# A change to a kernel

A Trainium2 kernel in Tile for eight cores. Each change is traced through the code before it is run; then its result is given, and at the end why.

## The inputs

From the reference program:

~~~python
D_MODEL = 1024
BATCH = 1
SEQ = 256
DEPTH = 1
POOL_WINDOWS = (2, 4, 8, 16)
POOL_GROUPS = 4
POOL_GROUP_DIM = 128
POOL_WIDTH = POOL_GROUPS * POOL_GROUP_DIM
SB_HEADS = 8
SB_HEAD_DIM = 64
SB_WIDTH = SB_HEADS * SB_HEAD_DIM
Q_BLOCK = 128
IN_COLS = POOL_WIDTH + 3 * SB_WIDTH + 2 * D_MODEL
N_EXPERTS = 32
TOP_K = 4
D_EXPERT = D_MODEL
SWIGLU_LIMIT = 7.0
SWIGLU_ALPHA = 1.702
EXPERT_BLOCK = 256
EPS = 1e-6
kernel_name = "hybrid_pool_stickbreaking_moe_block"
_drawn_inputs = setup_float32
def setup_float32(seed: int = 0) -> dict:
    key = jax.random.key(0)
    ks = jax.random.split(key, 20)
    f32 = jnp.float32
    nrm = lambda k, shape, fan_in: jax.random.normal(k, shape, f32) * (fan_in ** -0.5)
    L = DEPTH
    return {
        "x": jax.random.normal(ks[0], (BATCH, SEQ, D_MODEL), f32),
        "norm1_g": 1.0 + 0.05 * jax.random.normal(ks[1], (L, D_MODEL), f32),
        "w_in": nrm(ks[2], (L, D_MODEL, IN_COLS), D_MODEL),
        "q_norm_g": 1.0 + 0.05 * jax.random.normal(ks[3], (L, SB_HEAD_DIM), f32),
        "k_norm_g": 1.0 + 0.05 * jax.random.normal(ks[4], (L, SB_HEAD_DIM), f32),
        "w_pool_grp": nrm(ks[5], (L, POOL_GROUPS, POOL_GROUP_DIM, POOL_GROUP_DIM), POOL_GROUP_DIM),
        "pool_scale": 1.0 + 0.1 * jax.random.normal(ks[6], (L, POOL_WIDTH), f32),
        "w_pool_up": nrm(ks[7], (L, POOL_WIDTH, D_MODEL), POOL_WIDTH),
        "w_attn_up": nrm(ks[8], (L, SB_WIDTH, D_MODEL), SB_WIDTH),
        "w_out": nrm(ks[9], (L, D_MODEL, D_MODEL), D_MODEL),
        "norm2_g": 1.0 + 0.05 * jax.random.normal(ks[10], (L, D_MODEL), f32),
        "w_router": nrm(ks[11], (L, D_MODEL, N_EXPERTS), D_MODEL),
        "b_router": 0.01 * jax.random.normal(ks[12], (L, N_EXPERTS), f32),
        "w_gate_up": nrm(ks[13], (L, N_EXPERTS, D_MODEL, 2 * D_EXPERT), D_MODEL),
        "b_gate_up": 0.01 * jax.random.normal(ks[14], (L, N_EXPERTS, 2 * D_EXPERT), f32),
        "w_down": nrm(ks[15], (L, N_EXPERTS, D_EXPERT, D_MODEL), D_EXPERT),
        "b_down": 0.01 * jax.random.normal(ks[16], (L, N_EXPERTS, D_MODEL), f32),
    }
def setup_float32(seed=0):
    import zlib
    import numpy as np
    out = dict(_drawn_inputs(seed))
    spreads = {}
    factors = {'b_router': 3.474, 'b_gate_up': 8.0, 'b_down': 8.0, 'q_norm_g': 3.04}
    for name, (base, spread) in spreads.items():
        noise = np.random.default_rng([zlib.crc32(name.encode()), seed]).standard_normal(out[name].shape)
        drawn = base * np.exp(spread * noise) if base else spread * noise
        out[name] = __import__('jax').numpy.asarray(drawn.astype(out[name].dtype))
    for name, factor in factors.items():
        out[name] = (out[name] * factor).astype(out[name].dtype)
    return out
def setup_inputs():
    return {k: jnp.asarray(v).astype(jnp.bfloat16) for k, v in setup_float32(0).items()}
~~~

## The kernel

This version passes the check below. Parts that the changes do not touch are left out, as marked.

~~~python
import numpy as np
import concourse.bass as bass
from concourse import mybir
BF = mybir.dt.bfloat16
F16 = mybir.dt.float16
F32 = mybir.dt.float32
ALU = mybir.AluOpType
ACT = mybir.ActivationFunctionType
AX = mybir.AxisListType
GROUPS = [list(range(8))]
EPS = 1e-6
CAP = 64
DEPTH = 3
RING = 28
def input_shard_spec():
    ax = ("core_a", "core_b", "hbm")
    return {
        "w_pool_up": (None, None, ax),
        "w_attn_up": (None, None, ax),
        "w_out": (None, None, ax),
        "w_router": (None, ax, None),
        "w_gate_up": (None, ax, None, None),
        "b_gate_up": (None, ax, None),
        "w_down": (None, ax, None, None),
        "b_down": (None, ax, None),
    }
def kernel(tc, ins, outs):
    nc = tc.nc
    out = outs[0]
    SYNC = mybir.DependencyInfo(mybir.DependencyClass.Sync, mybir.DependencyReason.DATA)
    NOSYNC = mybir.DependencyInfo(mybir.DependencyClass.NoSync, mybir.DependencyReason.DATA)
# ... lines 32 to 35 left out
    core_tab = nc.inline_tensor(core_np, name="core_tab")
    with (
        tc.sbuf_pool(name="const", bufs=1) as cp,
        tc.sbuf_pool(name="ring", bufs=RING) as rp,
        tc.sbuf_pool(name="keep", bufs=1) as sp,
        tc.psum_pool(name="pm", bufs=8) as pm,
    ):
        t_cm = tc.sbuf_pool(name="early", bufs=1)
        tp = t_cm.__enter__()
        def ps(name, shape=(128, 512), dt=F32):
            return pm.tile(list(shape), dt, name=name, tag="m")
        nc.scalar.preload_act_table_set("natural_log_exp_and_others")
        pid = nc.sync.partition_id()
        vpid = nc.vector.partition_id()
        apid = nc.scalar.partition_id()
        x_sb = tp.tile([128, 2, 1024], BF, name="x_sb")
        for j in range(2):
            nc.sync.dma_start(out=x_sb[:, j, :], in_=ins["x"][0, j * 128:(j + 1) * 128, :])
        w_in = ins["w_in"]
        w_p = tp.tile([128, 8, 4, 64], BF, name="w_p")
        w_g = tp.tile([128, 8, 2, 128], BF, name="w_g")
        for m in range(4):
            nc.sync.dma_start(out=w_p[:, :, m, :], in_=w_in[0, :, bass.ds(pid * 64 + m * 512, 64)].rearrange("(k p) f -> p k f", p=128))
        for m in range(2):
            nc.sync.dma_start(out=w_g[:, :, m, :], in_=w_in[0, :, bass.ds(pid * 128 + 2048 + m * 1024, 128)].rearrange("(k p) f -> p k f", p=128))
        wgrp = tp.tile([128, 4, 128], BF, name="wgrp")
        nc.sync.dma_start(out=wgrp[:], in_=ins["w_pool_grp"][0].rearrange("g c d -> (g c) d").rearrange("(p k) d -> p k d", k=4))
        wpu = tp.tile([128, 4, 128], BF, name="wpu")
        nc.sync.dma_start(out=wpu[:], in_=ins["w_pool_up"][0].rearrange("(k p) f -> p k f", p=128))
        wau = tp.tile([128, 4, 128], BF, name="wau")
        nc.sync.dma_start(out=wau[:], in_=ins["w_attn_up"][0].rearrange("(p k) f -> p k f", k=4))
        wout = tp.tile([128, 8, 128], BF, name="wout")
        nc.sync.dma_start(out=wout[:], in_=ins["w_out"][0].rearrange("(p k) f -> p k f", k=8))
        va = sp.tile([128, 128], BF, name="va")
        vb = sp.tile([128, 128], BF, name="vb")
        nc.vector.memset(va[:], 0.0)
        nc.vector.memset(vb[:], 0.0)
        core_c = cp.tile([128, 2], F32, name="core_c")
        nc.scalar.dma_start(out=core_c[:], in_=core_tab[bass.ds(apid, 1), :, :].rearrange("a p c -> (a p) c"))
        nc.scalar.dma_start(out=va[0:8, :], in_=ins["norm1_g"][0].rearrange("(k p) -> k p", p=128))
        nc.scalar.dma_start(out=va[8:9, 0:64], in_=ins["q_norm_g"][:, :])
        nc.scalar.dma_start(out=va[9:10, 0:64], in_=ins["k_norm_g"][:, :])
        issued = []
        def piece(src, shape, name, depth=DEPTH):
            t = rp.tile(shape, BF, name=name, tag="w")
            ins_ = nc.sync.dma_start(out=t[:], in_=src)
            if len(issued) >= depth:
                tc.add_manual_dep(ins_.ins, issued[-depth].ins.name, SYNC, reason="depth")
            issued.append(ins_)
            return t
        wgu = {}
        for e in range(4):
            for k in range(8):
                wgu[e, k] = piece(ins["w_gate_up"][0, e, k * 128:(k + 1) * 128, :], [128, 2048], f"wgu{e}_{k}")
        wdn = {}
        down_order = [(c, e) for c in (0, 1) for e in range(4)] + [(2, 0), (2, 1), (3, 0), (3, 1), (2, 2), (2, 3), (3, 2), (3, 3)]
        ahead = 0
        for c, e in down_order:
            src = ins["w_down"][0, e, :, c * 256:(c + 1) * 256].rearrange("(k p) f -> p k f", p=128)
            cuts = {(2, 3): (0, 4, 8), (3, 2): (0, 4, 8), (3, 3): (0, 4, 6, 8)}.get((c, e), (0, 8))
            for k0, k1 in zip(cuts, cuts[1:]):
                if (c, e) == (2, 3) or (c == 3 and e > 1):
                    ahead += 1
                t = piece(src[:, k0:k1, :], [128, k1 - k0, 256], f"wdn{c}_{e}_{k0}", depth=DEPTH + ahead)
                for k in range(k0, k1):
                    wdn[c, e, k] = t[:, k - k0, :]
        ones = cp.tile([128, 128], F32, name="ones")
        nc.vector.memset(ones[:], 1.0)
        ident = cp.tile([128, 128], F32, name="ident")
        nc.gpsimd.affine_select(out=ident[:], in_=ones[:], pattern=[[1, 128]], compare_op=ALU.is_equal, fill=0.0, base=0, channel_multiplier=-1)
        id16 = cp.tile([128, 128], F16, name="id16")
        nc.vector.tensor_copy(id16[:], ident[:])
        idbf = cp.tile([128, 128], BF, name="idbf")
        nc.vector.tensor_copy(idbf[:], ident[:])
        epsc = cp.tile([128, 1], F32, name="epsc")
        nc.vector.memset(epsc[:], EPS)
        on16 = cp.tile([128, 128], F16, name="on16")
        nc.vector.memset(on16[:], 1.0)
        onbf = cp.tile([1, 128], BF, name="onbf")
        nc.vector.memset(onbf[:], 1.0)
        tr16 = cp.tile([128, 128], F16, name="tr16")
        nc.gpsimd.affine_select(out=tr16[:], in_=on16[:], pattern=[[1, 128]], compare_op=ALU.is_gt, fill=0.0, base=0, channel_multiplier=-1)
        ts16 = cp.tile([128, 128], F16, name="ts16")
        nc.gpsimd.affine_select(out=ts16[:], in_=on16[:], pattern=[[-1, 128]], compare_op=ALU.is_gt, fill=0.0, base=0, channel_multiplier=1)
        zbf = cp.tile([128, 128], BF, name="zbf")
        nc.vector.memset(zbf[:], 0.0)
        ngm = cp.tile([128, 128], BF, name="ngm")
        nc.gpsimd.affine_select(out=ngm[:], in_=zbf[:], pattern=[[1, 128]], compare_op=ALU.is_gt, fill=-1e30, base=0, channel_multiplier=-1)
        iotc = cp.tile([128, CAP], F32, name="iotc")
        nc.gpsimd.iota(iotc[:], pattern=[[1, CAP]], base=-4096, channel_multiplier=0, allow_small_or_imprecise_dtypes=True)
        iot4 = cp.tile([128, 4, CAP], F32, name="iot4")
        nc.gpsimd.iota(iot4[:, 0:3, :], pattern=[[0, 3], [1, CAP]], base=-4096, channel_multiplier=0, allow_small_or_imprecise_dtypes=True)
        nc.gpsimd.iota(iot4[:, 3, :].rearrange("p (b a m) -> p b a m", b=2, m=2), pattern=[[2, 2], [4, 16], [1, 2]], base=-4096, channel_multiplier=0, allow_small_or_imprecise_dtypes=True)
        diff = tp.tile([128, 2, 256], F32, name="diff")
        nc.gpsimd.iota(diff[:], pattern=[[-128, 2], [1, 256]], base=0, channel_multiplier=-1, allow_small_or_imprecise_dtypes=True)
        cnt = tp.tile([128, 256], F32, name="cnt")
        nc.gpsimd.iota(cnt[:], pattern=[[1, 256]], base=1, channel_multiplier=0, allow_small_or_imprecise_dtypes=True)
        mw = tp.tile([128, 2, 256], F32, name="mw")
        mw16 = tp.tile([128, 2, 256], F16, name="mw16")
# ... lines 135 to 144 left out
        wr = tp.tile([128, 32], BF, name="wr")
        nc.gpsimd.dma_start(out=wr[:], in_=ins["w_router"][0])
        br = sp.tile([1, 32], BF, name="br")
        nc.gpsimd.dma_start(out=br[:], in_=ins["b_router"][:, :])
        bdn = sp.tile([4, 1024], BF, name="bdn")
# ... lines 150 to 152 left out
        vta = cp.tile([128, 16], F32, name="vta")
        nc.vector.tensor_copy(vta[:], ps_va[:, 0:16])
        self32 = cp.tile([128, 16], F32, name="self32")
        nc.vector.tensor_reduce(out=self32[:], in_=ident[:].rearrange("p (r a) -> p a r", a=16), axis=AX.X, op=ALU.add)
        selr = cp.tile([128, 16], BF, name="selr")
        nc.vector.tensor_copy(selr[:], self32[:])
        iop = cp.tile([128, 1], F32, name="iop")
        nc.gpsimd.iota(iop[:], pattern=[[0, 1]], base=0, channel_multiplier=1, allow_small_or_imprecise_dtypes=True)
        own = cp.tile([128, 1], F32, name="own")
# ... lines 162 to 165 left out
        ss = tp.tile([128, 2], F32, name="ss")
        rs1 = tp.tile([128, 2], F32, name="rs1")
        hn = tp.tile([128, 2, 1024], F16, name="hn")
# ... lines 169 to 174 left out
        hT = tp.tile([128, 8, 256], F16, name="hT")
        for h in range(2):
# ... lines 177 to 181 left out
            for k4 in range(4):
                k = h * 4 + k4
                if k4 % 2:
                    nc.scalar.activation(hT[:, k, :], pt[:, k4, :], ACT.Copy, scale=vta[:, k:k + 1])
                else:
                    nc.vector.tensor_scalar(hT[:, k, :], pt[:, k4, :], vta[:, k:k + 1], None, op0=ALU.mult)
        def allgather(dst, src, pat, stream="ag", **sizes):
            with tc.collective(replica_groups=GROUPS, shared_outs=[dst], sems=1, stream=stream) as cc:
                (recv,) = cc.sems
                inc = cc.remote_dma_broadcast_einops(dst, src, remote_sem=recv, repeat=pat, sizes=sizes or None)
                cc.wait_inc(recv, inc, acquire=[dst])
                return cc.last_trigger
        last = []
        def pe(mm):
            if last:
                tc.add_manual_dep(mm.ins, last[0].ins.name, NOSYNC, reason="order")
            last[:] = [mm]
        ps_p4 = ps("ps_p4", [128, 2, 4, 64])
        for j in range(2):
            for k in range(8):
                nc.tensor.matmul(ps_p4[:, j, :, :], hT[:, k, j * 128:(j + 1) * 128], w_p[:, k, :, :], start=(k == 0), stop=(k == 7))
        qsq = tp.tile([128, 2, 2, 64], F32, name="qsq")
        nc.scalar.activation(qsq[:], ps_p4[:, :, 1:3, :], ACT.Square)
        uv = tp.tile([128, 2, 2, 64], F16, name="uv")
        nc.vector.tensor_copy(uv[:], ps_p4[:, :, 0::3, :])
        qr = tp.tile([128, 2, 2], F32, name="qr")
        nc.vector.tensor_reduce(out=qr[:], in_=qsq[:], axis=AX.X, op=ALU.add)
        nc.scalar.activation(qr[:], qr[:], ACT.Ln, bias=epsc[:], scale=1.0 / 64)
        nc.scalar.activation(qr[:], qr[:], ACT.Exp, scale=-0.5)
        qn = tp.tile([128, 2, 2, 64], F16, name="qn")
        nc.vector.tensor_tensor(qn[:], ps_p4[:, :, 1:3, :], qr[:].unsqueeze(3).broadcast_to([128, 2, 2, 64]), op=ALU.mult)
        ps_d = ps("ps_d", [64, 256])
        nc.tensor.matmul(ps_d[:, 0:128], uv[:, 0, 0, :], mw16[:, 0, 0:128], start=True, stop=True)
        nc.tensor.matmul(ps_d[:, 128:256], uv[:, 0, 0, :], mw16[:, 0, 128:256], start=True, stop=False)
        nc.tensor.matmul(ps_d[:, 128:256], uv[:, 1, 0, :], mw16[:, 1, 128:256], start=False, stop=True)
        dT = tp.tile([64, 256], F16, name="dT")
        nc.scalar.activation(dT[:], ps_d[:], ACT.Copy, scale=-1.0)
        dA = tp.tile([128, 4, 256], F16, name="dA")
        allgather(dA[:], dT[:], "R (a k) f -> S (R a) k f", k=4)
        sg = tp.tile([128, 2, 256], F32, name="sg")
        ps_g = ps("ps_g", [128, 2, 256])
        def gate(s):
            for k in range(8):
                pe(nc.tensor.matmul(ps_g[:, s, :], w_g[:, k, s, :], hT[:, k, :], start=(k == 0), stop=(k == 7)))
        ps_vb = ps("ps_vb", [128, 128], BF)
        nc.tensor.transpose(ps_vb[:], vb[:], idbf[:])
        vt = cp.tile([128, 96], F32, name="vt")
        nc.vector.tensor_copy(vt[:], ps_vb[:, 0:96])
        g2own = cp.tile([128, 1], F32, name="g2own")
        nc.vector.tensor_copy(g2own[:], vt[:, bass.ds(vpid, 1)])
        ps_t = ps("ps_t", [64, 2, 256], F16)
        for m in range(2):
            for j in range(2):
                pe(nc.tensor.transpose(ps_t[:, m, j * 128:(j + 1) * 128], qn[:, j, m, :], id16[:]))
        qk = tp.tile([64, 2, 256], F16, name="qk")
        nc.scalar.activation(qk[:, 0, :], ps_t[:, 0, :], ACT.Copy, scale=vta[0:64, 8:9])
        nc.vector.tensor_scalar(qk[:, 1, :], ps_t[:, 1, :], vta[0:64, 9:10], None, op0=ALU.mult)
        ps_z = ps("ps_z", [128, 384])
        pe(nc.tensor.matmul(ps_z[:, 0:128], qk[:, 1, 0:128], qk[:, 0, 0:128], start=True, stop=False))
        pe(nc.tensor.matmul(ps_z[:, 0:128], idbf[:], ngm[:], start=False, stop=True))
        pe(nc.tensor.matmul(ps_z[:, 128:256], qk[:, 1, 0:128], qk[:, 0, 128:256], start=True, stop=True))
        pe(nc.tensor.matmul(ps_z[:, 256:384], qk[:, 1, 128:256], qk[:, 0, 128:256], start=True, stop=False))
        pe(nc.tensor.matmul(ps_z[:, 256:384], idbf[:], ngm[:], start=False, stop=True))
        mixT = tp.tile([128, 4, 256], F16, name="mixT")
        ps_m = [ps(f"ps_m{g}", [128, 256]) for g in range(4)]
        for k in range(4):
            for g in range(4):
                pe(nc.tensor.matmul(ps_m[g][:], wgrp[32 * g:32 * g + 32, k, :], dA[32 * g:32 * g + 32, k, :], start=(k == 0), stop=(k == 3)))
        gate(0)
        za = tp.tile([128, 384], F32, name="za")
        nc.scalar.activation(za[:], ps_z[:], ACT.Abs, scale=0.125)
        nc.scalar.activation(za[:], za[:], ACT.Exp, scale=-1.0)
        nc.scalar.activation(za[:], za[:], ACT.Ln, bias=1.0)
        zp = tp.tile([128, 384], F32, name="zp")
        nc.vector.tensor_scalar(zp[:], ps_z[:], 0.125, 0.0, op0=ALU.mult, op1=ALU.max)
        lb = tp.tile([128, 384], F32, name="lb")
        nc.vector.tensor_scalar(lb[:], ps_z[:], 0.125, 0.0, op0=ALU.mult, op1=ALU.min)
        l1 = tp.tile([128, 384], F16, name="l1")
        nc.vector.scalar_tensor_tensor(l1[:], zp[:], 60000.0, za[:], op0=ALU.min, op1=ALU.add)
        nc.vector.tensor_tensor(lb[:], lb[:], za[:], op=ALU.subtract)
        ps_r = ps("ps_r", [128, 384])
        pe(nc.tensor.matmul(ps_r[:, 0:128], ts16[:], l1[:, 0:128], start=True, stop=True))
        pe(nc.tensor.matmul(ps_r[:, 256:384], ts16[:], l1[:, 256:384], start=True, stop=True))
        pe(nc.tensor.matmul(ps_r[:, 128:256], ts16[:], l1[:, 128:256], start=True, stop=False))
        pe(nc.tensor.matmul(ps_r[:, 128:256], on16[:], l1[:, 256:384], start=False, stop=True))
        le = nc.vector.tensor_tensor(lb[:], lb[:], ps_r[:], op=ALU.subtract)
        aT = tp.tile([128, 384], F16, name="aT")
        ae = nc.scalar.activation(aT[:], lb[:], ACT.Exp)
        ps_a = ps("ps_a", [64, 256])
        pe(nc.tensor.matmul(ps_a[:, 0:128], uv[:, 0, 1, :], aT[:, 0:128], start=True, stop=True))
        pe(nc.tensor.matmul(ps_a[:, 128:256], uv[:, 0, 1, :], aT[:, 128:256], start=True, stop=False))
        pe(nc.tensor.matmul(ps_a[:, 128:256], uv[:, 1, 1, :], aT[:, 256:384], start=False, stop=True))
        at = tp.tile([64, 256], F16, name="at")
        ac = nc.scalar.copy(at[:], ps_a[:])
        gate(1)
        atA = tp.tile([128, 4, 256], F16, name="atA")
        allgather(atA[:], at[:], "R (a k) f -> S (R a) k f", k=4)
        for g in range(4):
            mx = nc.vector.tensor_scalar(mixT[:, g, :], ps_m[g][:], vt[:, 8 + g:9 + g], None, op0=ALU.mult)
            tc.add_manual_dep(mx.ins, le.ins.name, NOSYNC, reason="order")
        for s in range(2):
            mi = nc.vector.tensor_scalar(sg[:, s, :], ps_g[:, s, :], -1.0, 80.0, op0=ALU.mult, op1=ALU.min)
            tc.add_manual_dep(mi.ins, le.ins.name, NOSYNC, reason="order")
            si = nc.scalar.activation(sg[:, s, :], sg[:, s, :], ACT.Exp)
            tc.add_manual_dep(si.ins, ac.ins.name, NOSYNC, reason="order")
            nc.scalar.activation(sg[:, s, :], sg[:, s, :], ACT.Ln, bias=1.0)
            nc.scalar.activation(sg[:, s, :], sg[:, s, :], ACT.Exp, scale=-1.0)
        ps_po = ps("ps_po", [128, 256])
        for g in range(4):
            pe(nc.tensor.matmul(ps_po[:], wpu[:, g, :], mixT[:, g, :], start=(g == 0), stop=(g == 3)))
        t1 = tp.tile([128, 256], F32, name="t1")
        nc.vector.tensor_tensor(t1[:], sg[:, 0, :], ps_po[:], op=ALU.mult)
        ps_ao = ps("ps_ao", [128, 256])
        for k in range(4):
            pe(nc.tensor.matmul(ps_ao[:], wau[:, k, :], atA[:, k, :], start=(k == 0), stop=(k == 3)))
        t2 = tp.tile([128, 256], F32, name="t2")
        nc.vector.tensor_tensor(t2[:], sg[:, 1, :], ps_ao[:], op=ALU.mult)
        mg = tp.tile([128, 256], F16, name="mg")
        nc.vector.tensor_tensor(mg[:], t1[:], t2[:], op=ALU.add)
        mgA = tp.tile([128, 8, 256], F16, name="mgA")
        allgather(mgA[:], mg[:], "R (a k) f -> S (R a) k f", k=8)
        xc = tp.tile([128, 2, 128], BF, name="xc")
        nc.vector.tensor_copy(xc[:], x_sb[:, :, bass.ds(vpid * 128, 128)])
        wrf = tp.tile([128, 32], F32, name="wrf")
        nc.vector.tensor_scalar(wrf[:], wr[:], g2own[:], None, op0=ALU.mult)
        ps_xt = ps("ps_xt", [128, 256])
        for j in range(2):
            nc.tensor.matmul(ps_xt[:, j * 128:(j + 1) * 128], xc[:, j, :], idbf[:], start=(j == 0), stop=False, skip_group_check=True)
        for s in range(8):
            nc.tensor.matmul(ps_xt[:], wout[:, s, :], mgA[:, s, :], start=False, stop=(s == 7), skip_group_check=True)
        ps_x1 = ps("ps_x1", [128, 2, 128])
        for j in range(2):
            nc.tensor.matmul(ps_x1[:, j, :], idbf[:], xc[:, j, :], start=True, stop=False)
            for s in range(8):
                nc.tensor.matmul(ps_x1[:, j, :], mgA[:, s, j * 128:(j + 1) * 128], wout[:, s, :], start=False, stop=(s == 7))
        x1g = tp.tile([128, 256], F32, name="x1g")
        x1s = tp.tile([128, 256], F32, name="x1s")
# ... lines 319 to 324 left out
        pk = tp.tile([128, 194], F32, name="pk")
        nc.scalar.copy(pk[:, 0:128].bitcast(BF), ps_x1[:].rearrange("p j c -> p (j c)"))
        nc.vector.tensor_copy(pk[:, 128:194], ps_lp[:].rearrange("p j c -> p (j c)"))
        pkA = sp.tile([128, 8, 194], F32, name="pkA")
        allgather(pkA[:], pk[:], "R p f -> S p R f")
        ps_br = ps("ps_br", [128, 32])
        nc.tensor.matmul(ps_br[:], onbf[:], br[:], start=True, stop=True)
        brB = tp.tile([128, 32], F32, name="brB")
        nc.vector.tensor_copy(brB[:], ps_br[:])
        ls = tp.tile([128, 2, 33], F32, name="ls")
        nc.vector.tensor_reduce(out=ls[:].rearrange("p j c -> p (j c)"), in_=pkA[:, :, 128:194].rearrange("p s f -> p f s"), axis=AX.X, op=ALU.add)
        rs2 = sp.tile([128, 2], F32, name="rs2")
        nc.scalar.activation(rs2[:], ls[:, :, 32], ACT.Ln, bias=epsc[:], scale=1.0 / 1024)
        nc.scalar.activation(rs2[:], rs2[:], ACT.Exp, scale=-0.5)
        lg = tp.tile([128, 2, 32], F32, name="lg")
        t8 = tp.tile([128, 2, 8], F32, name="t8")
        nm = tp.tile([128, 2], F32, name="nm")
        ex = sp.tile([128, 2, 32], F32, name="ex")
        mk = sp.tile([128, 2, 32], F32, name="mk")
        sm = sp.tile([128, 2], F32, name="sm")
# ... lines 345 to 351 left out
        mk16 = sp.tile([128, 2, 32], F16, name="mk16")
        m4 = tp.tile([128, 2, 4], F32, name="m4")
        m416 = tp.tile([128, 2, 4], F16, name="m416")
# ... lines 355 to 360 left out
        px = sp.tile([128, 2, 4], F32, name="px")
        nc.vector.scalar_tensor_tensor(px[:], m4[:], -4096.0, ps_p[:], op0=ALU.mult, op1=ALU.add)
        h2 = sp.tile([128, 2, 1024], F16, name="h2")
# ... lines 364 to 371 left out
        P = tp.tile([128, 2, 4, CAP], F16, name="P")
        for j in range(2):
            nc.vector.tensor_tensor(P[:, j, :, :], iot4[:], px[:, j, :].unsqueeze(2).broadcast_to([128, 4, CAP]), op=ALU.is_equal)
        xg = sp.tile([128, 8, 4 * CAP], F16, name="xg")
# ... lines 376 to 386 left out
        nmax = sp.tile([1, 1], F32, name="nmax")
        nc.vector.tensor_reduce(out=nmax[:], in_=ps_n[0:1, :], axis=AX.X, op=ALU.max)
        ngt = sp.tile([1, 3], F32, name="ngt")
        for r in range(3):
            nc.vector.tensor_scalar(ngt[:, r:r + 1], nmax[:], float(CAP * (r + 1)), None, op0=ALU.is_gt)
        nrf = sp.tile([1, 1], F32, name="nrf")
        nc.vector.tensor_reduce(out=nrf[:], in_=ngt[:], axis=AX.X, op=ALU.add)
        nri = sp.tile([1, 1], mybir.dt.int32, name="nri")
        nc.vector.tensor_copy(nri[:], nrf[:])
        base = sp.tile([128, 2, 1024], BF, name="base")
# ... lines 397 to 401 left out
        g4 = sp.tile([128, 2, 4], F32, name="g4")
# ... lines 403 to 405 left out
        g416 = sp.tile([128, 2, 4], F16, name="g416")
        nc.vector.tensor_copy(g416[:], g4[:])
        SG = tp.tile([128, 2, 4, CAP], F16, name="SG")
# ... lines 409 to 414 left out
        sgt = sp.tile([128, 2, 256], F16, name="sgt")
# ... lines 416 to 419 left out
        gT = sp.tile([4, 256], F16, name="gT")
# ... lines 421 to 424 left out
        def swiglu(b, pg, a):
            G = mp.tile([128, 8, CAP], F32, name="G", bufs=2)
            S = mp.tile([128, 8, CAP], F32, name="S", bufs=2)
            L = mp.tile([128, 8, CAP], F32, name="L", bufs=2)
            nc.vector.tensor_tensor(G[:], pg[0], b[:, 0:8].unsqueeze(2).broadcast_to([128, 8, CAP]), op=ALU.add)
            nc.vector.tensor_scalar(G[:], G[:], 7.0, None, op0=ALU.min)
            nc.scalar.activation(S[:], G[:], ACT.Sigmoid, scale=1.702)
            nc.vector.tensor_tensor(L[:], pg[1], b[:, 8:16].unsqueeze(2).broadcast_to([128, 8, CAP]), op=ALU.add)
            nc.vector.tensor_scalar(L[:], L[:], 7.0, -7.0, op0=ALU.min, op1=ALU.max)
            nc.vector.tensor_tensor(S[:], S[:], G[:], op=ALU.mult)
            nc.vector.scalar_tensor_tensor(a[:].rearrange("p j c -> p (j c)"), L[:].rearrange("p j c -> p (j c)"), 1.0, S[:].rearrange("p j c -> p (j c)"), op0=ALU.add, op1=ALU.mult)
        def overflow():
# ... lines 437 to 439 left out
            with tc.If(nr > 0):
                ext = mp.tile([128, 2, 1024], F32, name="ext")
                nc.vector.memset(ext[:], 0.0)
                wt = mp.tile([128, 2048], BF, name="wt")
                P2 = mp.tile([128, 2, CAP], F16, name="P2")
                SG2 = mp.tile([128, 2, CAP], F16, name="SG2")
                xg2 = mp.tile([128, 8, CAP], F16, name="xg2")
                xgk = mp.tile([128, CAP], F16, name="xgk")
                gu2 = mp.tile([128, 16, CAP], F32, name="gu2")
                bb = mp.tile([128, 16], F32, name="bb")
                sgt2 = mp.tile([64, 256], F16, name="sgt2")
                act2 = mp.tile([128, 8, CAP], F16, name="act2")
                yx = mp.tile([64, 256], BF, name="yx")
                pg = [ps(f"ph{h}", [128, 8, CAP]) for h in range(2)]
                ps_x = ps("ps_x", [128, 256])
                ps_y = ps("ps_y", [64, 256])
                ps_t2 = ps("ps_t2", [64, 256], F16)
                with tc.For_i(0, nr):
                    nc.vector.tensor_scalar(px[:], px[:], float(CAP), None, op0=ALU.subtract)
                    with tc.For_i(0, 4) as e:
# ... lines 460 to 479 left out
                        for c in range(4):
# ... lines 481 to 485 left out
                            for j in range(2):
                                nc.tensor.matmul(ps_x[:], sgt2[:, j * 128:(j + 1) * 128], yx[:], start=True, stop=True)
                                blk = ext[:, j, c * 256:(c + 1) * 256]
                                nc.vector.tensor_tensor(blk, blk, ps_x[:], op=ALU.add)
                nc.vector.tensor_tensor(base[:], base[:], ext[:], op=ALU.add)
        def all_slots():
            nc.vector.tensor_copy(mk16[:], mk[:])
            ps_pa = ps("ps_pa", [128, 2, 32])
            nc.tensor.matmul(ps_pa[:, 0, :], tr16[:], mk16[:, 0, :], start=True, stop=True)
            nc.tensor.matmul(ps_pa[:, 1, :], on16[:], mk16[:, 0, :], start=True, stop=False)
            nc.tensor.matmul(ps_pa[:, 1, :], tr16[:], mk16[:, 1, :], start=False, stop=True)
            pxa = mp.tile([128, 2, 32], F32, name="pxa")
            nc.vector.scalar_tensor_tensor(pxa[:], mk[:], -4096.0, ps_pa[:], op0=ALU.mult, op1=ALU.add)
            ga = mp.tile([128, 2, 32], F32, name="ga")
            for j in range(2):
                nc.vector.tensor_scalar(ga[:, j, :], ex[:, j, :], sm[:, j:j + 1], None, op0=ALU.mult)
            shp = [128, 8, CAP]
            for e in (2, 3):
                sga[e] = mp.tile([128, 2, 8, CAP], F16, name=f"sga{e}", tag=f"sy{e}")
                for j in range(2):
                    t = sga[e][:, j, :, :]
                    nc.vector.tensor_tensor(t, iotc[:].unsqueeze(1).broadcast_to(shp), pxa[:, j, e::4].unsqueeze(2).broadcast_to(shp), op=ALU.is_equal)
                    nc.gpsimd.tensor_tensor(t, t, ga[:, j, e::4].unsqueeze(2).broadcast_to(shp), op=ALU.mult)
        def all_scatter(e):
            ps_s = ps(f"ps_s{e}", [128, 4, 256], F16)
            for k in range(4):
                for j in range(2):
                    pe(nc.tensor.transpose(ps_s[:, k, j * 128:(j + 1) * 128], sga[e][:, j, :, k::4].rearrange("p r a -> p (r a)"), id16[:]))
            sgta[e] = mp.tile([128, 4, 256], F16, name=f"sgta{e}")
            nc.scalar.copy(sgta[e][:], ps_s[:])
        act = {}
        sga = {}
        sgta = {}
        for e in range(4):
# ... lines 520 to 524 left out
            act[e] = sp.tile([128, 8, CAP], F16, name=f"act{e}")
            if e == 0:
                overflow()
            swiglu(vt[:, 32 + 16 * e:48 + 16 * e], [t[:] for t in pg], act[e])
            if e == 1:
                all_slots()
        last.clear()
        def warm(t, n):
            for i in range(n):
                pe(nc.tensor.matmul(t[:], idbf[:], base[:, 0, 0:256], start=True, stop=True))
        def send(c):
            po = mp.tile([128, 512], BF, name=f"po{c}", tag="po", bufs=3)
            nc.scalar.copy(po[:, 0:256], pso[c][0][:])
            nc.vector.tensor_copy(po[:, 256:512], pso[c][1][:])
            rv[c] = mp.tile([128, 512], BF, name=f"rv{c}")
            with tc.collective(replica_groups=GROUPS, shared_outs=[rv[c][:]], sems=1, stream=f"aa{c}") as cc:
                (recv,) = cc.sems
                inc = cc.remote_dma_broadcast_einops(rv[c][:], po[:], remote_sem=recv, rearrange="R (S a) f -> S (R a) f")
                cc.wait_inc(recv, inc, acquire=[rv[c][:]])
        def collect(c, eng):
            ps_q = ps(f"ps_q{c}", [16, 512])
            pe(nc.tensor.matmul(ps_q[:], selr[:], rv[c][:], start=True, stop=True))
            rd = mp.tile([16, 512], BF, name=f"rd{c}")
            if eng is nc.scalar:
                nc.scalar.copy(rd[:], ps_q[:])
            else:
                held[:] = [nc.vector.tensor_copy(rd[:], ps_q[:])]
            return rd
        def gather(c, rd):
            f = mp.tile([128, 2, 256], BF, name=f"fn{c}")
            trig = allgather(f[:].rearrange("p j f -> p (j f)"), rd[:], "R a f -> S (R a) f", stream=f"ag{c}")
            tc.add_manual_dep(trig.ins, sent[-1].ins.name, NOSYNC, reason="order")
            sent.append(trig)
            return f
        def begin(c):
            pso[c] = [ps(f"ps_o{c}_{j}", [128, 256]) for j in range(2)]
            for j in range(2):
                pe(nc.tensor.matmul(pso[c][j][:], idbf[:], base[:, j, c * 256:(c + 1) * 256], start=True, stop=False))
                pe(nc.tensor.matmul(pso[c][j][:], gT[:, j * 128:(j + 1) * 128], bdn[:, c * 256:(c + 1) * 256], start=False, stop=False))
        def pair(c, q, n=0):
            ps_y = ps(f"ps_y{c}_{q}", [128, 256])
            warm(ps_y, n)
            for k in range(8):
                for h in range(2):
                    e = 2 * q + h
                    pe(nc.tensor.matmul(ps_y[h * 64:(h + 1) * 64, :], act[e][:, k, :], wdn[c, e, k], start=(k == 0), stop=(k == 7)))
            ysb[c, q] = mp.tile([128, 256], BF, name=f"ysb{c}_{q}", tag="ysb", bufs=4)
            nc.vector.tensor_copy(ysb[c, q][:], ps_y[:])
        def scatter(c, q, stop=False):
            for j in range(2):
                pe(nc.tensor.matmul(pso[c][j][:], sgt[:, q, j * 128:(j + 1) * 128], ysb[c, q][:], start=False, stop=stop))
        def spread(h, ps_y):
            yl = mp.tile([128, 256], BF, name=f"yl{h}")
            nc.scalar.copy(yl[h * 64:(h + 1) * 64, :], ps_y)
            n = h + 1
            for b in range(n):
                r = 64 // n
                t = mp.tile([128, 4 // n, 256], BF, name=f"ya{h}{b}", tag=f"sy{2 + b}{h}" if h else "sy2")
                trig = allgather(t[:], yl[h * 64 + b * r:h * 64 + (b + 1) * r, :], "R (a k) f -> S (R a) k f", stream=f"ya{h}{b}", k=4 // n)
                sent.append(trig)
                for k in range(4 // n):
                    ya.append(t[:, k, :])
        rv, ysb, pso = {}, {}, {}
        ya = []
        held, sent = [], []
        begin(0)
        pair(0, 0)
        begin(1)
        all_scatter(2)
        scatter(0, 0)
        pair(1, 0)
        all_scatter(3)
        pair(0, 1)
        scatter(1, 0)
        begin(2)
        scatter(0, 1, True)
        send(0)
        pair(1, 1, 4)
        begin(3)
        pair(2, 0, 4)
        pair(3, 0, 4)
        scatter(1, 1, True)
        send(1)
        scatter(2, 0)
        rd0 = collect(0, nc.scalar)
        scatter(3, 0, True)
        send(3)
        pair(2, 1, 4)
        ps_l = [ps(f"ps_y3_{2 + h}", [128, 256]) for h in range(2)]
        warm(ps_l[0], 2)
        for h in range(2):
            rows = ps_l[h][h * 64:(h + 1) * 64, :]
            for k in range(8):
                pe(nc.tensor.matmul(rows, act[2 + h][:, k, :], wdn[3, 2 + h, k], start=(k == 0), stop=(k == 7)))
                if (h, k) == (0, 3):
                    scatter(2, 1, True)
                    send(2)
                    warm(ps_l[1], 2)
            spread(h, rows)
        ps_f = [ps(f"ps_f{j}", [128, 256]) for j in range(2)]
        f3 = gather(3, collect(3, nc.scalar))
        f0 = gather(0, rd0)
        f1 = gather(1, collect(1, nc.scalar))
        f2 = gather(2, collect(2, nc.vector))
        def add(j, i):
            pe(nc.tensor.matmul(ps_f[j][:], sgta[2 + i // 4][:, i % 4, j * 128:(j + 1) * 128], ya[i], start=(i == 0), stop=(i == 7)))
        for i0, i1 in ((0, 4), (4, 6)):
            for j in range(2):
                for i in range(i0, i1):
                    add(j, i)
        for j in range(2):
            pe(nc.tensor.matmul(ps_f[j][:], idbf[:], f3[:, j, :], start=False, stop=False))
        for j in range(2):
            for i in (6, 7):
                add(j, i)
        fin = mp.tile([128, 2, 256], BF, name="fin")
        nc.vector.tensor_copy(fin[:, 0, :], ps_f[0][:])
        fc = nc.scalar.copy(fin[:, 1, :], ps_f[1][:])
        for c, f in ((0, f0), (1, f1), (3, fin), (2, f2)):
            st = (nc.scalar if c == 2 else nc.sync).dma_start(out=out[0, :, c * 256:(c + 1) * 256].rearrange("(j p) f -> p j f", j=2), in_=f[:])
            if c == 0:
                tc.add_manual_dep(st.ins, held[0].ins.name, SYNC, reason="the last exchanges go first")
            if c == 2:
                tc.add_manual_dep(st.ins, fc.ins.name, NOSYNC, reason="order")
        m_cm.__exit__(None, None, None)
~~~

## The check

Each version is built for the chip and then run in the instruction-level simulator with its race detector on. The run must end, and the outputs must be finite and agree with the reference within bounds. A version can fail by a data race, a semaphore race, a deadlock, NaN or inf, wrong values, a read of memory that it has not written, or a refusal by the build. The simulator fills memory that was never written with NaN and refuses most reads of bytes that still belong to an earlier tile. Tile gives a tile its slot at its first write; tiles of one tag take their slots in the order in which the code first writes them, while other ready work may be reordered; a deadlock over slots is found when the kernel is built.

## Change 1, to the kernel above

~~~diff
--- before.py
+++ after.py
@@ -15,8 +15,6 @@
 def input_shard_spec():
     ax = ("core_a", "core_b", "hbm")
     return {
-        "w_pool_up": (None, None, ax),
-        "w_attn_up": (None, None, ax),
         "w_out": (None, None, ax),
         "w_router": (None, ax, None),
         "w_gate_up": (None, ax, None, None),
@@ -53,19 +51,17 @@
             nc.sync.dma_start(out=x_sb[:, j, :], in_=ins["x"][0, j * 128:(j + 1) * 128, :])
         w_in = ins["w_in"]
         w_p = tp.tile([128, 8, 4, 64], BF, name="w_p")
-        w_g = tp.tile([128, 8, 2, 128], BF, name="w_g")
+        w_g = tp.tile([128, 8, 256], BF, name="w_g")
         for m in range(4):
             nc.sync.dma_start(out=w_p[:, :, m, :], in_=w_in[0, :, bass.ds(pid * 64 + m * 512, 64)].rearrange("(k p) f -> p k f", p=128))
-        for m in range(2):
-            nc.sync.dma_start(out=w_g[:, :, m, :], in_=w_in[0, :, bass.ds(pid * 128 + 2048 + m * 1024, 128)].rearrange("(k p) f -> p k f", p=128))
+        nc.sync.dma_start(out=w_g[:], in_=w_in[0, :, bass.ds(pid * 256 + 2048, 256)].rearrange("(k p) f -> p k f", p=128))
         wgrp = tp.tile([128, 4, 128], BF, name="wgrp")
         nc.sync.dma_start(out=wgrp[:], in_=ins["w_pool_grp"][0].rearrange("g c d -> (g c) d").rearrange("(p k) d -> p k d", k=4))
         wpu = tp.tile([128, 4, 128], BF, name="wpu")
-        nc.sync.dma_start(out=wpu[:], in_=ins["w_pool_up"][0].rearrange("(k p) f -> p k f", p=128))
         wau = tp.tile([128, 4, 128], BF, name="wau")
-        nc.sync.dma_start(out=wau[:], in_=ins["w_attn_up"][0].rearrange("(p k) f -> p k f", k=4))
+        for c in range(4):
+            nc.sync.dma_start(out=wpu[:, :, c * 32:(c + 1) * 32], in_=ins["w_pool_up"][0, :, bass.ds(pid * 32 + c * 256, 32)].rearrange("(k p) f -> p k f", p=128))
         wout = tp.tile([128, 8, 128], BF, name="wout")
-        nc.sync.dma_start(out=wout[:], in_=ins["w_out"][0].rearrange("(p k) f -> p k f", k=8))
         va = sp.tile([128, 128], BF, name="va")
         vb = sp.tile([128, 128], BF, name="vb")
         nc.vector.memset(va[:], 0.0)
@@ -77,6 +73,10 @@
         nc.scalar.dma_start(out=va[9:10, 0:64], in_=ins["k_norm_g"][:, :])
         issued = []
         def piece(src, shape, name, depth=DEPTH):
+            if len(issued) == 1:
+                for c in range(4):
+                    nc.sync.dma_start(out=wau[:, :, c * 32:(c + 1) * 32], in_=ins["w_attn_up"][0, :, bass.ds(pid * 32 + c * 256, 32)].rearrange("(p k) f -> p k f", k=4))
+                nc.sync.dma_start(out=wout[:].rearrange("p (c s) f -> p c s f", s=2), in_=ins["w_out"][0].rearrange("(c p s) f -> p c s f", c=4, s=2))
             t = rp.tile(shape, BF, name=name, tag="w")
             ins_ = nc.sync.dma_start(out=t[:], in_=src)
             if len(issued) >= depth:
@@ -219,10 +219,12 @@
         dA = tp.tile([128, 4, 256], F16, name="dA")
         allgather(dA[:], dT[:], "R (a k) f -> S (R a) k f", k=4)
         sg = tp.tile([128, 2, 256], F32, name="sg")
+        sg16 = tp.tile([128, 512], F16, name="sg16")
+        sgA = tp.tile([128, 512], F16, name="sgA")
         ps_g = ps("ps_g", [128, 2, 256])
         def gate(s):
             for k in range(8):
-                pe(nc.tensor.matmul(ps_g[:, s, :], w_g[:, k, s, :], hT[:, k, :], start=(k == 0), stop=(k == 7)))
+                pe(nc.tensor.matmul(ps_g[:, s, :], w_g[:, k, s::2], hT[:, k, :], start=(k == 0), stop=(k == 7)))
         ps_vb = ps("ps_vb", [128, 128], BF)
         nc.tensor.transpose(ps_vb[:], vb[:], idbf[:])
         vt = cp.tile([128, 96], F32, name="vt")
@@ -252,7 +254,7 @@
         nc.scalar.activation(za[:], ps_z[:], ACT.Abs, scale=0.125)
         nc.scalar.activation(za[:], za[:], ACT.Exp, scale=-1.0)
         nc.scalar.activation(za[:], za[:], ACT.Ln, bias=1.0)
-        zp = tp.tile([128, 384], F32, name="zp")
+        zp = tp.tile([128, 384], F32, name="zp", tag="zp")
         nc.vector.tensor_scalar(zp[:], ps_z[:], 0.125, 0.0, op0=ALU.mult, op1=ALU.max)
         lb = tp.tile([128, 384], F32, name="lb")
         nc.vector.tensor_scalar(lb[:], ps_z[:], 0.125, 0.0, op0=ALU.mult, op1=ALU.min)
@@ -285,21 +287,29 @@
             si = nc.scalar.activation(sg[:, s, :], sg[:, s, :], ACT.Exp)
             tc.add_manual_dep(si.ins, ac.ins.name, NOSYNC, reason="order")
             nc.scalar.activation(sg[:, s, :], sg[:, s, :], ACT.Ln, bias=1.0)
-            nc.scalar.activation(sg[:, s, :], sg[:, s, :], ACT.Exp, scale=-1.0)
-        ps_po = ps("ps_po", [128, 256])
-        for g in range(4):
-            pe(nc.tensor.matmul(ps_po[:], wpu[:, g, :], mixT[:, g, :], start=(g == 0), stop=(g == 3)))
-        t1 = tp.tile([128, 256], F32, name="t1")
-        nc.vector.tensor_tensor(t1[:], sg[:, 0, :], ps_po[:], op=ALU.mult)
-        ps_ao = ps("ps_ao", [128, 256])
-        for k in range(4):
-            pe(nc.tensor.matmul(ps_ao[:], wau[:, k, :], atA[:, k, :], start=(k == 0), stop=(k == 3)))
-        t2 = tp.tile([128, 256], F32, name="t2")
-        nc.vector.tensor_tensor(t2[:], sg[:, 1, :], ps_ao[:], op=ALU.mult)
-        mg = tp.tile([128, 256], F16, name="mg")
-        nc.vector.tensor_tensor(mg[:], t1[:], t2[:], op=ALU.add)
+            nc.scalar.activation(sg16[:, s * 256:(s + 1) * 256], sg[:, s, :], ACT.Exp, scale=-1.0)
+        with tc.collective(replica_groups=GROUPS, shared_outs=[sgA[:]], sems=1, stream="gt") as cc:
+            (recv,) = cc.sems
+            inc = cc.remote_dma_broadcast_einops(sgA[:], sg16[:], remote_sem=recv, rearrange="R (S a) f -> S (R a) f")
+            cc.wait_inc(recv, inc, acquire=[sgA[:]])
+        ps_po = ps("ps_po", [128, 2, 256])
+        ps_ao = ps("ps_ao", [128, 2, 256])
+        for s in range(2):
+            for g in range(4):
+                pe(nc.tensor.matmul(ps_po[0:64, s, :], wpu[:, g, s::2], mixT[:, g, :], start=(g == 0), stop=(g == 3)))
+        for s in range(2):
+            for k in range(4):
+                pe(nc.tensor.matmul(ps_ao[64:128, s, :], wau[:, k, s::2], atA[:, k, :], start=(k == 0), stop=(k == 3)))
+        t1 = tp.tile([64, 512], F16, name="t1", tag="zp")
+        nc.vector.tensor_tensor(t1[:], sgA[0:64, :], ps_po[0:64, :, :].rearrange("p s f -> p (s f)"), op=ALU.mult)
+        t2 = tp.tile([64, 2, 256], F16, name="t2")
+        mg = tp.tile([64, 512], F16, name="mg")
+        for s in range(2):
+            h = slice(s * 256, s * 256 + 256)
+            nc.vector.tensor_tensor(t2[:, s, :], sgA[64:128, h], ps_ao[64:128, s, :], op=ALU.mult)
+            nc.vector.tensor_tensor(mg[:, h], t1[:, h], t2[:, s, :], op=ALU.add)
         mgA = tp.tile([128, 8, 256], F16, name="mgA")
-        allgather(mgA[:], mg[:], "R (a k) f -> S (R a) k f", k=8)
+        allgather(mgA[:].rearrange("p (k s) f -> p k (s f)", s=2), mg[:], "R (k a) f -> S (R a) k f", k=4)
         xc = tp.tile([128, 2, 128], BF, name="xc")
         nc.vector.tensor_copy(xc[:], x_sb[:, :, bass.ds(vpid * 128, 128)])
         wrf = tp.tile([128, 32], F32, name="wrf")
@@ -529,9 +539,6 @@
             if e == 1:
                 all_slots()
         last.clear()
-        def warm(t, n):
-            for i in range(n):
-                pe(nc.tensor.matmul(t[:], idbf[:], base[:, 0, 0:256], start=True, stop=True))
         def send(c):
             po = mp.tile([128, 512], BF, name=f"po{c}", tag="po", bufs=3)
             nc.scalar.copy(po[:, 0:256], pso[c][0][:])
@@ -541,6 +548,9 @@
                 (recv,) = cc.sems
                 inc = cc.remote_dma_broadcast_einops(rv[c][:], po[:], remote_sem=recv, rearrange="R (S a) f -> S (R a) f")
                 cc.wait_inc(recv, inc, acquire=[rv[c][:]])
+                if sent:
+                    tc.add_manual_dep(cc.last_trigger.ins, sent[-1].ins.name, NOSYNC, reason="order")
+                sent.append(cc.last_trigger)
         def collect(c, eng):
             ps_q = ps(f"ps_q{c}", [16, 512])
             pe(nc.tensor.matmul(ps_q[:], selr[:], rv[c][:], start=True, stop=True))
@@ -553,7 +563,8 @@
         def gather(c, rd):
             f = mp.tile([128, 2, 256], BF, name=f"fn{c}")
             trig = allgather(f[:].rearrange("p j f -> p (j f)"), rd[:], "R a f -> S (R a) f", stream=f"ag{c}")
-            tc.add_manual_dep(trig.ins, sent[-1].ins.name, NOSYNC, reason="order")
+            if sent:
+                tc.add_manual_dep(trig.ins, sent[-1].ins.name, NOSYNC, reason="order")
             sent.append(trig)
             return f
         def begin(c):
@@ -561,9 +572,8 @@
             for j in range(2):
                 pe(nc.tensor.matmul(pso[c][j][:], idbf[:], base[:, j, c * 256:(c + 1) * 256], start=True, stop=False))
                 pe(nc.tensor.matmul(pso[c][j][:], gT[:, j * 128:(j + 1) * 128], bdn[:, c * 256:(c + 1) * 256], start=False, stop=False))
-        def pair(c, q, n=0):
+        def pair(c, q):
             ps_y = ps(f"ps_y{c}_{q}", [128, 256])
-            warm(ps_y, n)
             for k in range(8):
                 for h in range(2):
                     e = 2 * q + h
@@ -580,7 +590,9 @@
             for b in range(n):
                 r = 64 // n
                 t = mp.tile([128, 4 // n, 256], BF, name=f"ya{h}{b}", tag=f"sy{2 + b}{h}" if h else "sy2")
+                last_sent = sent[-1]
                 trig = allgather(t[:], yl[h * 64 + b * r:h * 64 + (b + 1) * r, :], "R (a k) f -> S (R a) k f", stream=f"ya{h}{b}", k=4 // n)
+                tc.add_manual_dep(trig.ins, last_sent.ins.name, NOSYNC, reason="order")
                 sent.append(trig)
                 for k in range(4 // n):
                     ya.append(t[:, k, :])
@@ -599,51 +611,45 @@
         begin(2)
         scatter(0, 1, True)
         send(0)
-        pair(1, 1, 4)
+        pair(1, 1)
         begin(3)
-        pair(2, 0, 4)
-        pair(3, 0, 4)
+        pair(2, 0)
+        pair(3, 0)
         scatter(1, 1, True)
         send(1)
         scatter(2, 0)
         rd0 = collect(0, nc.scalar)
         scatter(3, 0, True)
         send(3)
-        pair(2, 1, 4)
-        ps_l = [ps(f"ps_y3_{2 + h}", [128, 256]) for h in range(2)]
-        warm(ps_l[0], 2)
+        pair(2, 1)
+        ps_l = [ps(f"ps_y3_{2 + h}", [128, 256])[h * 64:(h + 1) * 64, :] for h in range(2)]
         for h in range(2):
-            rows = ps_l[h][h * 64:(h + 1) * 64, :]
             for k in range(8):
-                pe(nc.tensor.matmul(rows, act[2 + h][:, k, :], wdn[3, 2 + h, k], start=(k == 0), stop=(k == 7)))
+                pe(nc.tensor.matmul(ps_l[h], act[2 + h][:, k, :], wdn[3, 2 + h, k], start=(k == 0), stop=(k == 7)))
                 if (h, k) == (0, 3):
                     scatter(2, 1, True)
                     send(2)
-                    warm(ps_l[1], 2)
-            spread(h, rows)
-        ps_f = [ps(f"ps_f{j}", [128, 256]) for j in range(2)]
+            if h == 1:
+                f0 = gather(0, rd0)
+            spread(h, ps_l[h])
         f3 = gather(3, collect(3, nc.scalar))
-        f0 = gather(0, rd0)
         f1 = gather(1, collect(1, nc.scalar))
         f2 = gather(2, collect(2, nc.vector))
+        ps_f = [ps(f"ps_f{j}", [128, 256]) for j in range(2)]
         def add(j, i):
             pe(nc.tensor.matmul(ps_f[j][:], sgta[2 + i // 4][:, i % 4, j * 128:(j + 1) * 128], ya[i], start=(i == 0), stop=(i == 7)))
-        for i0, i1 in ((0, 4), (4, 6)):
+        for i0, i1 in ((0, 4), (4, 6), (6, 8)):
             for j in range(2):
                 for i in range(i0, i1):
                     add(j, i)
-        for j in range(2):
-            pe(nc.tensor.matmul(ps_f[j][:], idbf[:], f3[:, j, :], start=False, stop=False))
-        for j in range(2):
-            for i in (6, 7):
-                add(j, i)
         fin = mp.tile([128, 2, 256], BF, name="fin")
-        nc.vector.tensor_copy(fin[:, 0, :], ps_f[0][:])
-        fc = nc.scalar.copy(fin[:, 1, :], ps_f[1][:])
-        for c, f in ((0, f0), (1, f1), (3, fin), (2, f2)):
-            st = (nc.scalar if c == 2 else nc.sync).dma_start(out=out[0, :, c * 256:(c + 1) * 256].rearrange("(j p) f -> p j f", j=2), in_=f[:])
-            if c == 0:
-                tc.add_manual_dep(st.ins, held[0].ins.name, SYNC, reason="the last exchanges go first")
-            if c == 2:
-                tc.add_manual_dep(st.ins, fc.ins.name, NOSYNC, reason="order")
+        fc = [nc.vector.tensor_tensor(fin[:, j, :], ps_f[j][:], f3[:, j, :], op=ALU.add) for j in range(2)]
+        def store(q, c, src, j0=0, j1=2):
+            return q.dma_start(out=out[0, j0 * 128:j1 * 128, c * 256:(c + 1) * 256].rearrange("(j p) f -> p j f", p=128), in_=src[:, j0:j1, :])
+        st = store(nc.sync, 0, f0)
+        tc.add_manual_dep(st.ins, held[0].ins.name, SYNC, reason="the last exchanges go first")
+        store(nc.sync, 1, f1)
+        store(nc.scalar, 2, f2)
+        store(nc.sync, 3, fin, 0, 1)
+        store(nc.scalar, 3, fin, 1, 2)
         m_cm.__exit__(None, None, None)
~~~

### Trace

1. Hunks in order.
- `input_shard_spec`: `w_pool_up` and `w_attn_up` become whole on every core.
- Loads: `w_g` becomes `[128, 8, 256]` with one DMA; `wpu` arrives in four 32-column DMAs; the `wau` and `wout` loads leave this place.
- `piece`: at `len(issued) == 1` it issues four `wau` DMAs and one `wout` DMA in a new row order.
- Gate: new `sg16`, `sgA`; the stationary slice becomes `w_g[:, k, s::2]`. `zp` gets tag "zp".
- Mixer: new collective "gt"; `ps_po`, `ps_ao` become `[128, 2, 256]`; `t1` shares tag "zp"; `t2`, `mg` have 64 partitions; `mgA` is gathered with "(k a)".
- Tail: `warm` removed; triggers chained through `sent`; `gather(0)` moved forward; `ps_l` becomes views; `f3` is added on VectorE; stores split.

2. Which column does each gate row carry? `bass.ds(pid * 256 + 2048, 256)` ends at 4096 for pid 7, exactly IN_COLS = 512 + 1536 + 2048. Row p of `ps_g[:, s, :]` on core R is gate column 256R + 2p + s. The exchange "R (S a) f -> S (R a) f" places row 16S + a of R at row 16R + a of S. So `sgA[16R+a, s*256+f]` on S is column 256R + 32S + 2a + s. R = 0..3 gives the pool gate on rows 0..63; R = 4..7 gives the attention gate on rows 64..127.

3. Do the up-projections agree? `wpu[:, :, c*32:(c+1)*32]` holds columns 32·pid + 256c onward. `wpu[:, g, s::2]` has 64 entries; entry 16c + a is 32·pid + 256c + 2a + s. First c = 0, a = 0, s = 0: 32·pid on both sides. Middle c = 2, a = 5, s = 1: 32·pid + 523 on both. Last c = 3, a = 15, s = 1: 32·pid + 799 on both. `wau` uses the same columns and rows 4p + k; `atA` puts row 64R + 4a + k at partition 16R + a, again 4p + k.

4. Does the output projection agree? `mg` row 16k + a, half s, is column 32R + 256k + 2a + s. It lands at `mgA[16R+a, 2k+s, :]`, column 256k + 2p + s. `wout` uses "(c p s) f -> p c s f", row 256c + 2p + s at slot 2c + s. They match for all eight slots.

5. Can the gather address "(k a)"? In the source, k steps 16 partitions while the destination keeps k inside a partition's row. The Trainium skill's DMA page says an SBUF access pattern that steps partitions in a later dim mis-addresses. A single descriptor pattern would therefore need splitting per k. `remote_dma_broadcast_einops` takes the layout as einops and returns its own `inc`, which `cc.wait_inc(recv, inc, ...)` consumes, so a split would keep the count right. Its expansion is not printed. This remains a risk rather than a fault.

6. Are the new matmul outputs sound? `ps_po` and `ps_ao` take 2 × 256 × 4 = 2048 bytes, one bank each. For s = 0 the group runs g = 0..3 to its stop before s = 1 starts. The second start clears bits of the bank, not data (the skill's PSUM page), and s = 0 receives no more additions. Output rows 64..127 are quadrants 2 and 3, column tile 64, M = 64. All reads follow in program order, and Tile serializes the two engines on a bank.

7. Are the VectorE operands legal? `t1` reads `sgA[0:64]` and one PSUM operand, both at 0. `t2` reads SBUF and PSUM at 64 and writes at 0; the inputs agree, and the output quadrant is independent of theirs in the skill's held model. `mg` adds two SBUF operands both starting at partition 0, so no differing-quadrant pair arises.

8. Does "zp" deadlock? It has one slot. `zp` is written, then read last by `l1`; `t1` is first written after that. The slot is 1536 bytes and `t1` needs 1024. The release precedes anything `t1` feeds.

9. Does SBUF fit? Growth: `sg16` 1024 + `sgA` 1024 + `mg` 512 − `t1` 1024 = 1536 bytes. Printed tiles, padded to 32: ring 28 × 4096 = 114688; keep 27680; const 5056; early 64896. The sum is 212320, against about 212,800. This leaves about 500 bytes; without the shared "zp" slot it would exceed by about 500. Tiles in the omitted lines are not printed, so fit is shown only for the printed ones.

10. Who writes `wau` and `wout` before their reads? `piece` enters with `len(issued)` 0, 1, 2, ...; only the second call passes the test, and calls for `wgu` precede every use. The 64-byte runs cost speed only. `wout` is still sharded, 1024 × 128, and splits as 4 × 128 × 2.

11. Does the trigger chain close a cycle? Order: send 0, 1, 3, 2, ya00, ag0, ya10, ya11, ag3, ag1, ag2. Every new dependency points backward: `spread` takes `last_sent` before its own trigger, and `send(0)` finds `sent` empty. All cores run the same order. `rd0` exists before `gather(0, rd0)`.

12. Did `warm` supply anything needed? `pair` starts both 64-row halves itself, and they cover all rows read. `ps_l[h]` reads only its own rows. Banks at the tail: `pso[2]` two, then q0, y2_1, l0, l1, q3, q1 are eight; q2 reuses one released by the earlier copies. `ysb` with four slots: the fifth reuses 0_0, consumed by `scatter(0, 0)`; the seventh reuses 0_1, consumed by `scatter(0, 1, True)`.

13. Is the final sum complete? `add` runs i = 0..3, 4..5, 6..7, starting at 0 and stopping at 7. `f3` enters once, as the single SBUF operand beside `ps_f`. The stores cover columns 0, 256, 512, and 768 in two disjoint row halves. `held[0]` is set by `collect(2, nc.vector)` before use. Removing the `fc` dependency removes an ordering preference; `store(nc.scalar, 2, f2)` still depends on f2's acquisition.

14. Forecast: no certain fault appears. The riskiest new access is the "(k a)" gather; its mapping closes against the `wout` rearrangement, with the helper's expansion unseen. Next is the space margin of about 500 bytes, which the shared "zp" tag protects. A pass is the likelier outcome, with a build refusal the main alternative.

Verdict before the run: it passes the check (chance of passing: 75 in 100).

### Result

The version passed the check.

## Why change 1 passed

A near version read memory that it had not written, or went out of bounds:

~~~text
concourse.bass_interp.WorkerFailure: Worker process crashed during simulation: 1 (exit code 1), 2 (exit code 1), 3 (exit code 1), 4 (exit code 1), 6 (exit code 1), 7 (exit code 1), 8 (exit code 1)
Worker 1 raised ValueError: wout_138: access pattern [[4096, 4], [1, 4096]] at element offset 0, with 2-byte elements, spans bytes [0, 8192) of each partition, counted from the tensor's first byte there, but the tensor's bytes there are [0, 2048). On trn2 a run past the end does not wrap into the next partition: it lands on whatever is allocated after the tensor in the same one. Keep the access inside the tensor, or allocate one tensor that covers the whole range
[cut]
~~~

From that version to this one (the hunks that bear on the fault; 5 others are left out):

~~~diff
--- before.py
+++ after.py
@@ -62,8 +62,5 @@
         for c in range(4):
             nc.sync.dma_start(out=wpu[:, :, c * 32:(c + 1) * 32], in_=ins["w_pool_up"][0, :, bass.ds(pid * 32 + c * 256, 32)].rearrange("(k p) f -> p k f", p=128))
-        for c in range(4):
-            nc.sync.dma_start(out=wau[:, :, c * 32:(c + 1) * 32], in_=ins["w_attn_up"][0, :, bass.ds(pid * 32 + c * 256, 32)].rearrange("(p k) f -> p k f", k=4))
         wout = tp.tile([128, 8, 128], BF, name="wout")
-        wov = ins["w_out"][0].rearrange("(c r a k) f -> r c a (k f)", c=4, r=8, a=4)
         va = sp.tile([128, 128], BF, name="va")
         vb = sp.tile([128, 128], BF, name="vb")
@@ -78,6 +75,7 @@
         def piece(src, shape, name, depth=DEPTH):
             if len(issued) == 1:
-                for r in range(8):
-                    nc.sync.dma_start(out=wout[r * 16:(r + 1) * 16, :, :].rearrange("(c a) k f -> c a (k f)", c=4), in_=wov[r])
+                for c in range(4):
+                    nc.sync.dma_start(out=wau[:, :, c * 32:(c + 1) * 32], in_=ins["w_attn_up"][0, :, bass.ds(pid * 32 + c * 256, 32)].rearrange("(p k) f -> p k f", k=4))
+                nc.sync.dma_start(out=wout[:].rearrange("p (c s) f -> p c s f", s=2), in_=ins["w_out"][0].rearrange("(c p s) f -> p c s f", c=4, s=2))
             t = rp.tile(shape, BF, name=name, tag="w")
             ins_ = nc.sync.dma_start(out=t[:], in_=src)
@@ -312,5 +310,5 @@
             nc.vector.tensor_tensor(mg[:, h], t1[:, h], t2[:, s, :], op=ALU.add)
         mgA = tp.tile([128, 8, 256], F16, name="mgA")
-        allgather(mgA[:].rearrange("p (k s) f -> p k (s f)", s=2), mg[:], "R (a k) f -> S (R a) k f", k=4)
+        allgather(mgA[:].rearrange("p (k s) f -> p k (s f)", s=2), mg[:], "R (k a) f -> S (R a) k f", k=4)
         xc = tp.tile([128, 2, 128], BF, name="xc")
         nc.vector.tensor_copy(xc[:], x_sb[:, :, bass.ds(vpid * 128, 128)])
~~~

The easiest place to break is the `wout` load together with the layout of `mgA`. In the passing version both sides use column order 256c + 2p + s.

The near version kept "R (a k) f" in the gather and permuted the weights instead. It wrote `wout[r * 16:(r + 1) * 16, :, :].rearrange("(c a) k f -> c a (k f)", c=4)`. Here `c` steps 4 partitions, 4 × 1024 = 4096 elements, and the later dim `a` steps one partition of 1024. With the contiguous `(k f)` it merges into `[1, 4096]`, the printed pattern `[[4096, 4], [1, 4096]]`. That is 8192 bytes in a partition that holds 8 × 128 × 2 = 2048, so the simulator refused it at offset 0, the r = 0 slice.

The passing line is `wout[:].rearrange("p (c s) f -> p c s f", s=2)`. `p` leads with all 128 partitions, and `c`, `s`, `f` stay inside a row's 1024 elements. The permutation moved to "R (k a) f": `mg` row 16k + a lands in slot 2k + s at p = 16R + a, column 256k + 2p + s, the row that "(c p s) f" loads there.

The message states the limit: a run past the end of the tensor does not wrap into the next partition. That agrees with the rule step 5 cites, that the partition comes from dim 0 alone. The near version on a chip: not run.

The trace in hindsight. The forecast was right. Step 4 rightly matched all eight slots of `wout` and `mgA`, but the near version's layouts match each other too, so what separates the two versions is the SBUF side of the `wout` load. The byte totals of step 9 recount to 212320 and about 500 left, and the trigger order of step 11 holds.

Step 10 tested the `wout` load for its shape, 4 × 128 × 2; it did not ask whether partitions stay in dim 0, although step 5 cites that very rule for the gather.

The pass settles, for the build and the simulator, step 5's doubt about the helper's unseen expansion and step 9's about tiles in left-out lines. Both rested on unprinted code.

To carry over. When a weight's row order is permuted to match a gathered layout, check that the SBUF side of each load keeps partitions in the leading dim and that later dims stay within one partition's row, then match the column formula slot by slot.
